# A change to a kernel

A Trainium2 kernel in raw Bass. Each change is traced through the code before it is run; then its result is given, and at the end why.

## The inputs

From the reference program:

~~~python
D_MODEL = 2048
BATCH = 1
SEQ = 256
DEPTH = 1
CHUNK = 64
D_MIX = D_MODEL
D_LRU = D_MIX // 2
D_CONV = D_MIX - D_LRU
LRU_HEADS = 16
LRU_HEAD_DIM = D_LRU // LRU_HEADS
LRU_C = 8.0
LRU_CONV_W = 4
CONF_GROUPS = 16
CONF_CONV_W = 31
N_GROUPS = 4
EXPERTS_PER_GROUP = 8
TOP_K = 2
D_EXPERT = D_MODEL // 4
LN_EPS = 1e-5
DN_ALPHA = (2 * DEPTH) ** 0.25
DN_BETA = (8 * DEPTH) ** -0.25
kernel_name = "hymba_rglru_conformer_hiermoe_deepnorm"
_drawn_inputs = setup_inputs
def setup_inputs(seed: int = 0) -> dict:
    key = jax.random.key(seed)
    ks = jax.random.split(key, 32)
    f32 = jnp.float32
    L = DEPTH
    G, E, F = N_GROUPS, EXPERTS_PER_GROUP, D_EXPERT
    def nrm(k, shape, scale):
        return jax.random.normal(k, shape, f32) * scale
    u = jax.random.uniform(ks[10], (L, D_LRU), f32, 0.9, 0.999)
    s = u ** (1.0 / LRU_C)
    return {
        "x": nrm(ks[0], (BATCH, SEQ, D_MODEL), 1.0),
        "ln_in_g": 1.0 + nrm(ks[1], (D_MODEL,), 0.02),
        "ln_in_b": nrm(ks[2], (D_MODEL,), 0.02),
        "w_in": nrm(ks[3], (L, D_MODEL, 2 * D_LRU + 2 * D_CONV), D_MODEL ** -0.5),
        "lru_conv_w": nrm(ks[4], (L, LRU_CONV_W, D_LRU), LRU_CONV_W ** -0.5),
        "lru_conv_b": nrm(ks[5], (L, D_LRU), 0.02),
        "lru_w_a": nrm(ks[6], (L, LRU_HEADS, LRU_HEAD_DIM, LRU_HEAD_DIM), LRU_HEAD_DIM ** -0.5),
        "lru_b_a": nrm(ks[7], (L, D_LRU), 0.02),
        "lru_w_x": nrm(ks[8], (L, LRU_HEADS, LRU_HEAD_DIM, LRU_HEAD_DIM), LRU_HEAD_DIM ** -0.5),
        "lru_b_x": nrm(ks[9], (L, D_LRU), 0.02),
        "lru_lambda": jnp.log(s) - jnp.log1p(-s),
        "conf_conv_w": nrm(ks[11], (L, CONF_CONV_W, D_CONV), CONF_CONV_W ** -0.5),
        "conf_conv_b": nrm(ks[12], (L, D_CONV), 0.02),
        "conf_ln_g": 1.0 + nrm(ks[13], (L, D_CONV), 0.02),
        "conf_ln_b": nrm(ks[14], (L, D_CONV), 0.02),
        "w_out": nrm(ks[15], (L, D_MIX, D_MODEL), D_MIX ** -0.5 * DN_BETA),
        "ln1_g": 1.0 + nrm(ks[16], (L, D_MODEL), 0.02),
        "ln1_b": nrm(ks[17], (L, D_MODEL), 0.02),
        "router_group_w": nrm(ks[18], (L, D_MODEL, G), D_MODEL ** -0.5),
        "router_group_b": nrm(ks[19], (L, G), 0.01),
        "router_expert_w": nrm(ks[20], (L, D_MODEL, G * E), D_MODEL ** -0.5),
        "router_expert_b": nrm(ks[21], (L, G * E), 0.01),
        "exp_w_gate": nrm(ks[22], (L, G, E, D_MODEL, F), D_MODEL ** -0.5),
        "exp_w_up": nrm(ks[23], (L, G, E, D_MODEL, F), D_MODEL ** -0.5),
        "exp_w_down": nrm(ks[24], (L, G, E, F, D_MODEL), F ** -0.5 * DN_BETA),
        "ln2_g": 1.0 + nrm(ks[25], (L, D_MODEL), 0.02),
        "ln2_b": nrm(ks[26], (L, D_MODEL), 0.02),
    }
def setup_inputs(seed=0):
    import zlib
    import numpy as np
    out = dict(_drawn_inputs(seed))
    spreads = {}
    factors = {'lru_b_a': 64.0,
     'lru_b_x': 64.0,
     'conf_conv_b': 4.98,
     'conf_ln_g': 7.349,
     'conf_ln_b': 20.042,
     'router_group_b': 21.624,
     'router_expert_b': 24.625,
     'ln2_g': 20.393,
     'ln2_b': 21.606,
     'lru_conv_b': 3.896}
    for name, (base, spread) in spreads.items():
        noise = np.random.default_rng([zlib.crc32(name.encode()), seed]).standard_normal(out[name].shape)
        drawn = base * np.exp(spread * noise) if base else spread * noise
        out[name] = __import__('jax').numpy.asarray(drawn.astype(out[name].dtype))
    for name, factor in factors.items():
        out[name] = (out[name] * factor).astype(out[name].dtype)
    return out
~~~

## The kernel

This version passes the check below. Parts that the changes do not touch are left out, as marked.

~~~python
from contextlib import ExitStack
import concourse.bass as bass
from concourse import mybir
D = 2048
SEQ = 256
P = 128
TT = SEQ // P
KD = D // P
HALF = D // 2
CT = HALF // P
LRU_TAPS = 4
CONF_TAPS = 31
HEAD = 64
GROUPS = 4
PER_GROUP = 8
EXPERTS = GROUPS * PER_GROUP
F = D // 4
SLOTS = 64
BLOCKS = SEQ // SLOTS
ITEMS = (2 * SEQ - 1) // (SLOTS + 1)
ALPHA = 2.0 ** 0.25
EPS = 1e-5
LRU_C = 8.0
RING = 8
SLOT = 4096
MIX_SLOTS = 4
RAW = 2
PART = SLOT // 2
CHUNK = SLOT // KD
PAIRS = HALF // CHUNK
OUT_CHUNKS = D // CHUNK
GU_PIECES = 4
DOWN_PIECES = 2
KP = KD // GU_PIECES
PAIR = 2 * (GU_PIECES + DOWN_PIECES)
UNROLL = 2
BODY = UNROLL * PAIR
TURNS = BODY // RING
NPAIRS = EXPERTS // 2
LOOPS = NPAIRS // UNROLL
QUARTERS = 4
ROUNDS = 8
END_BANKS = (3, 0, 2)
ITEM_PIECES = GU_PIECES + DOWN_PIECES
VEC_COLS = 896
LAST_SLOT = 6
N_G0, N_B0, N_G1, N_B1 = (i * KD for i in range(4))
ROWS_N = 4 * KD
R_LCW = 0
R_LCB = R_LCW + LRU_TAPS * CT
R_BA, R_BX, R_LAM = R_LCB + CT, R_LCB + 2 * CT, R_LCB + 3 * CT
R_CCB, R_CLG, R_CLB = R_LCB + 4 * CT, R_LCB + 5 * CT, R_LCB + 6 * CT
ROWS_A = R_LCB + 7 * CT
R_CCW = ROWS_A
TAP_ROWS = CONF_TAPS * CT
IN_ORDER = [("value", 0), ("gate", 0), ("value", 1), ("gate", 1), ("x", 0), ("g", 0), ("value", 2), ("gate", 2),
            ("value", 3), ("gate", 3), ("x", 1), ("g", 1), ("x", 2), ("x", 3), ("g", 2), ("g", 3)]
QUARTER_OF = {"x": 0, "g": 1, "value": 2, "gate": 3}
def build(nc, io, out):
# ... lines 60 to 62 left out
    ALU = mybir.AluOpType
    ACT = mybir.ActivationFunctionType
    AX = mybir.AxisListType
    ctx = ExitStack()
    with ctx:
        def sb(name, shape, dt=f32):
            return ctx.enter_context(nc.sbuf_tensor(name, shape, dt))
        def sem(name):
            return ctx.enter_context(nc.semaphore(name))
        with ExitStack() as mixers:
            def early(name, shape, dt=f32):
                return mixers.enter_context(nc.sbuf_tensor(name, shape, dt))
# ... lines 75 to 84 left out
        rows = sb("rows", [P, TT, D])
        ident = sb("ident", [P, P])
        mean_w = sb("mean_w", [P, P])
        before = sb("before", [P, P])
# ... lines 89 to 93 left out
        stats = sb("stats", [P, TT, 8, 6])
# ... lines 95 to 108 left out
        psum = ctx.enter_context(nc.psum_tensor("psum", [P, 8, 512], f32))
# ... lines 110 to 117 left out
        part_hi = act_hi[:, :].rearrange("p (k t) -> p k t", k=KD)
        part_lo = act_lo[:, :].rearrange("p (k t) -> p k t", k=KD)
        used = [0]
        def tmp(*shape):
# ... lines 122 to 127 left out
            v = scratch[:, a:a + n]
            if len(shape) == 2:
                return v.rearrange("p (a b) -> p a b", a=shape[0])
            if len(shape) == 3:
                return v.rearrange("p (a b c) -> p a b c", a=shape[0], b=shape[1])
            return v
# ... lines 134 to 149 left out
        gelu = tmp(2, 2, SEQ)
        r_gate, i_gate, a_dec, a_sq, a_th, drive, state = (tmp(2, SEQ) for _ in range(7))
        xg = turned[:, 0:KD * P].rearrange("p (k s) -> p k s", k=KD)
        pick = turned[:, 2048:2304].rearrange("p (t s) -> p t s", t=TT)
        pick_w = turned[:, 2304:2560].rearrange("p (t s) -> p t s", t=TT)
        place = turned[:, 2560:3072].rearrange("p (a t) -> p a t", a=2)
        sig = turned[:, 3072:3328]
        hid = turned[:, 3328:3840].rearrange("p (a f) -> p a f", a=2)
        y_sb = scaling[:, 0:2048].rearrange("p (n c) -> p n c", n=4)
        hid_t = scaling[:, 2048:2560].rearrange("p (a c s) -> p a c s", a=2, c=2)
        x_here = [sem(f"x_here{t}") for t in range(TT)]
        params_here = sem("params_here")
        gates_here = sem("gates_here")
        gain_here = [sem(f"gain_here{i}") for i in range(3)]
        chunk_here = [sem(f"chunk_here{s}") for s in range(RAW)]
        arrived = [sem(f"arrived{s}") for s in range(RING)]
        consts = sem("consts")
        zeroed = sem("zeroed")
        params_turned = sem("params_turned")
        chan_ready = sem("chan_ready")
        vec = sem("vec")
        sca = sem("sca")
        var_ready = sem("var_ready")
        root_ready = sem("root_ready")
        norm_ready = sem("norm_ready")
        norm_here = sem("norm_here")
        norm_turned = sem("norm_turned")
        norm_p_ready = sem("norm_p_ready")
        logits_t = sem("logits_t")
        logits_copied = sem("logits_copied")
        h_turned = sem("h_turned")
        ht_act = sem("ht_act")
        ht_vec = sem("ht_vec")
        hi_act = sem("hi_act")
        hi_vec = sem("hi_vec")
        h_lo_ready = sem("h_lo_ready")
        w_hi_ready = sem("w_hi_ready")
        w_lo_ready = sem("w_lo_ready")
        w_used = sem("w_used")
        mix_hi = sem("mix_hi")
        mix_lo = sem("mix_lo")
        conf_sig_ready = sem("conf_sig_ready")
        glu_ready = sem("glu_ready")
        conv_ready = sem("conv_ready")
        mean_ready = sem("mean_ready")
        centred = sem("centred")
        square_ready = sem("square_ready")
        cvar_ready = sem("cvar_ready")
        conf_root = sem("conf_root")
        conf_normed = sem("conf_normed")
        conf_done = sem("conf_done")
        rates_in = sem("rates_in")
        rates_exp = sem("rates_exp")
        rates_ready = sem("rates_ready")
        lru_in_ready = sem("lru_in_ready")
        gelu_ready = sem("gelu_ready")
        a_in_ready = sem("a_in_ready")
        gates_ready = sem("gates_ready")
        decays_ready = sem("decays_ready")
        gap_ready = sem("gap_ready")
        scale_ready = sem("scale_ready")
        lru_done = sem("lru_done")
        state_ready = sem("state_ready")
        out_taken = sem("out_taken")
        h2_gained = sem("h2_gained")
        h2_ready = sem("h2_ready")
        h2_turned = sem("h2_turned")
        h2t_act = sem("h2t_act")
        h2t_vec = sem("h2t_vec")
        logits_ready = sem("logits_ready")
        exps_in = sem("exps_in")
        exps_ready = sem("exps_ready")
        masks_ready = sem("masks_ready")
        ranks_ready = sem("ranks_ready")
        items_ready = sem("items_ready")
        onehot_ready = sem("onehot_ready")
        xg_gathered = sem("xg_gathered")
        xg_copied = sem("xg_copied")
        place_turned = sem("place_turned")
# ... lines 229 to 269 left out
        def chunk_no(q, i):
            return IN_ORDER.index((q, i))
        def chunk_bank(q, i):
            return psum[:, chunk_no(q, i) % 4, :].rearrange("p (a b) -> p a b", a=2)
        def bank_part(f):
            return slice(None), slice(4 * (f % 4), 4 * (f % 4) + 4), slice(f // 4 * P, (f // 4 + 1) * P)
        def raw_part(j):
            slot, b = raw_slot[j // 2 % RAW], j % 2
            return slot[:, :, b * P:(b + 1) * P] if j < 2 * len(IN_ORDER) else slot[:, b * CT:(b + 1) * CT, :]
        def split_part(w, j):
            return w[:, j % 2, :].rearrange("p (k c) -> p k c", k=KD if j < 2 * len(IN_ORDER) else CT)
        def gather_bank(n, q):
            return 4 + q if isinstance(n, int) and n == 0 else 0
        block = ctx.enter_context(nc.Block())
        @block.sync
        def _(sp):
            for t in range(TT):
                sp.dma_start(rows[:, t, :], x_v[t]).then_inc(x_here[t], 16)
            def load_chunk(i, src):
                if i >= RAW:
                    sp.wait_ge(w_lo_ready, 2 * (i - RAW) + 2)
                sp.dma_start(raw_slot[i % RAW], src).then_inc(chunk_here[i % RAW], 16)
# ... lines 292 to 297 left out
            def load(s, q, expert, down):
                if not down:
                    for w, src in enumerate((w_gate_v, w_up_v)):
                        sp.dma_start(gu_slot[s][:, w], src[bass.ds(expert, 1), q].rearrange(
                            "o p k f -> (o p) k f")).then_inc(arrived[s], 16)
                else:
                    for c in range(2):
                        sp.dma_start(down_slot[s][:, c], w_down_v[bass.ds(expert, 1), q, c].rearrange(
                            "o p d -> (o p) d")).then_inc(arrived[s], 16)
            def await_piece(n, j):
                pair, q = n + j // PAIR, j % PAIR
                if q < 2 * GU_PIECES:
                    sp.wait_ge(gu_used, pair * 2 * GU_PIECES + q + 1)
                elif q < 2 * GU_PIECES + 2:
                    sp.wait_ge(down_used, pair + 1)
                else:
                    sp.wait_ge(y_done, pair * 4 + 4)
            def load_body(g):
                for j in range(BODY):
                    s = j % RING
                    if isinstance(g, int) and g == 0 and j < RAW:
                        sp.wait_ge(w_lo_ready, 2 * (len(in_cols) + OUT_CHUNKS - RAW + s) + 2)
                    elif isinstance(g, int) and g == 0 and j < MIX_SLOTS:
                        sp.wait_ge(w_used, 2 * (len(in_cols) + OUT_CHUNKS))
                    elif isinstance(g, int) and g == 0 and j < RING:
                        sp.wait_ge(lru_done, PAIRS)
# ... lines 324 to 334 left out
            def load_item(i):
                expert = sp.value_load(items[0:1, 1, bass.ds(i, 1)], min_val=0, max_val=EXPERTS - 1)
                for q in range(ITEM_PIECES):
                    if isinstance(i, int):
                        await_piece((LOOPS - 1) * UNROLL, BODY - RING + q)
                    elif q == 0:
                        sp.wait_ge(i_down, i)
                    load(q, q % GU_PIECES, expert, q >= GU_PIECES)
# ... lines 343 to 353 left out
            for t, cols, part, n in ((0, slice(0, D), out_part, 1), (1, slice(0, VEC_COLS), out_part, 2),
                                     (1, slice(VEC_COLS, D), pool_part, 1)):
                sp.wait_ge(part, n)
                sp.dma_start(out_v[t][:, cols], total[:, t, cols]).then_inc(stored, 16)
            sp.wait_ge(stored, 16 * 3)
        @block.gpsimd
        def _(pool):
# ... lines 361 to 395 left out
            def lower_w(j):
                pool.wait_ge(w_hi_ready, j + 1)
                nc.gpsimd.tensor_tensor(split_part(w_lo, j), raw_part(j), split_part(w_hi, j), ALU.subtract).then_inc(w_lo_ready, 1)
            lower_w(0)
            for f in range(0, 4 * TT, 2):
# ... lines 401 to 411 left out
            for t in range(TT):
                pool.wait_ge(norm_ready, TT + t + 1)
                pool.wait_ge(h2_turned, 4 * (t + 1))
                nc.gpsimd.tensor_tensor(rows[:, t, :], rows[:, t, :], gain1, ALU.mult).then_inc(h2_gained, 1)
            pool.wait_ge(h2_gained, TT)
            nc.gpsimd.tensor_tensor(rows[:, TT - 1, :], rows[:, TT - 1, :], shift1, ALU.add).then_inc(h2_ready, 1)
            for t in range(TT):
                pool.wait_ge(h2_ready, TT)
# ... lines 420 to 426 left out
            pool.wait_ge(pool_gained, 1)
            nc.gpsimd.tensor_tensor(rest, rest, shift2[:, VEC_COLS:], ALU.add).then_inc(pool_part, 1)
        @block.scalar
        def _(act):
            def load_rows(dst, name, r, n, done):
                src = io[name]
                src = src.rearrange("(c q) -> c q", q=P) if len(src.shape) == 1 else (
                    src.rearrange("l (c q) -> (l c) q", q=P) if len(src.shape) == 2 else
                    src.rearrange("l k (c q) -> (l k c) q", q=P))
                act.dma_start(dst[r:r + n, :], src).then_inc(done, 16)
            for name, r in (("ln_in_g", N_G0), ("ln_in_b", N_B0), ("ln1_g", N_G1), ("ln1_b", N_B1)):
                load_rows(raw_n, name, r, KD, norm_here)
# ... lines 439 to 449 left out
            def upper_w(j):
                if j % 2 == 0:
                    i = j // 2
                    act.wait_ge(chunk_here[i % RAW], 16 * (i // RAW + 1))
                if j >= 2:
                    act.wait_ge(w_used, j - 1)
                nc.scalar.copy(split_part(w_hi, j), raw_part(j)).then_inc(w_hi_ready, 1)
            act.wait_ge(norm_turned, 1)
            nc.scalar.copy(norm_p[:, :], psum[:, 3, 0:ROWS_N]).then_inc(norm_p_ready, 1)
            act.wait_ge(norm_p_ready, 1)
            def even_banks(dst, turned_sem, done, g, b, split=False):
                for f in range(0, 4 * TT, 2):
                    act.wait_ge(turned_sem, f + 1)
                    for k in range(4):
                        kk = 4 * (f % 4) + k
                        ins = nc.scalar.activation(dst[:, kk, (f // 4) * P:(f // 4 + 1) * P], psum[:, 4 + f % 4, k * P:(k + 1) * P],
                                                   ACT.Identity, bias=norm_p[:, b + kk:b + kk + 1],
                                                   scale=norm_p[:, g + kk:g + kk + 1])
                    ins.then_inc(done, 1)
                    if split:
                        act.wait_ge(done, f // 2 + 1)
                        part = bank_part(f)
                        nc.scalar.copy(part_hi[part], dst[part]).then_inc(hi_act, 1)
            upper_w(0)
            even_banks(h_in_t, h_turned, ht_act, N_G0, N_B0, split=True)
# ... lines 475 to 480 left out
            def conf_gate(i):
                act.wait_ge(w_used, 2 * chunk_no("gate", i) + 2)
                if i >= 2:
                    act.wait_ge(glu_ready, i - 1)
                nc.scalar.activation(conf_sig[:, i % 2], chunk_bank("gate", i), ACT.Sigmoid).then_inc(conf_sig_ready, 1)
            def lru_take(i):
                act.wait_ge(w_used, 2 * chunk_no("x", i) + 2)
                if i >= 2:
                    act.wait_ge(a_in_ready, i - 1)
                nc.scalar.copy(lru_in[:, i % 2, :, LRU_TAPS - 1:], chunk_bank("x", i)).then_inc(lru_in_ready, 1)
            def lru_gelu(i):
                act.wait_ge(w_used, 2 * chunk_no("g", i) + 2)
                if i >= 2:
                    act.wait_ge(lru_done, i - 1)
                nc.scalar.activation(gelu[:, i % 2], chunk_bank("g", i), ACT.Gelu_apprx_tanh).then_inc(gelu_ready, 1)
# ... lines 496 to 514 left out
            def lru_root(i):
                act.wait_ge(gap_ready, i + 1)
                nc.scalar.activation(a_th, a_sq, ACT.Sqrt).then_inc(scale_ready, 1)
            def conf_square(_):
                act.wait_ge(centred, 1)
                nc.scalar.activation(square, conv, ACT.Square).then_inc(square_ready, 1)
            def conf_deviation(_):
                act.wait_ge(cvar_ready, 1)
                nc.scalar.activation(conf_rstd, psum[:, 7, 0:SEQ], ACT.Sqrt, bias=eps[:, 0:1]).then_inc(conf_root, 1)
# ... lines 524 to 555 left out
            def take_quarter(n, q):
                act.wait_ge(xg_gathered, n * QUARTERS + q + 1)
                bank = gather_bank(n, q)
                nc.scalar.copy(xg[:, q * 4:(q + 1) * 4, :], psum[:, bank, :].rearrange(
                    "p (k s) -> p k s", k=4)).then_inc(xg_copied, 1)
            def take_place(n, parity):
                act.wait_ge(place_turned, n + 1)
                nc.scalar.copy(place[:, parity, :], psum[:, 2, 0:SEQ]).then_inc(place_copied, 1)
            def silu(n, e):
                act.wait_ge(gu_used, (n * 2 + e + 1) * GU_PIECES)
                nc.scalar.activation(sig, psum[:, 1, 0:F // 2], ACT.Silu).then_inc(silu_done, 1)
            def take_hid(n, e):
                act.wait_ge(hid_turned, n * 2 + e + 1)
                nc.scalar.copy(hid_t[:, e], psum[:, 2, 0:2 * P].rearrange("p (c s) -> p c s", c=2)).then_inc(hid_copied, 1)
# ... lines 570 to 615 left out
        def _(dve):
            steps = [0]
            def step(ins):
                steps[0] += 1
                ins.then_inc(vec, 1)
                return steps[0]
            def link(ins):
                dve.wait_ge(vec, step(ins))
            V = nc.vector
            def moments_of(t, src, pieces, width):
                for i in range(pieces):
                    link(V.bn_stats(out=stats[:, t, i, :], in_=src[:, t, i * width:(i + 1) * width]))
                aggregate(t, pieces)
            def aggregate(t, pieces):
                V.bn_aggr(out=moments[:, t, :], in_=stats[:, t, 0:pieces, :].rearrange("p a b -> p (a b)")).then_inc(var_ready, 1)
            def standardise(t, n, src):
                dve.wait_ge(root_ready, n)
                link(V.reciprocal(rstd[:, t:t + 1], rstd[:, t:t + 1]))
                return V.tensor_scalar(out=src[:, t, :], in0=src[:, t, :], scalar1=moments[:, t, 0:1],
                                       scalar2=rstd[:, t:t + 1], op0=ALU.subtract, op1=ALU.mult)
# ... lines 636 to 638 left out
            for t in range(TT):
                standardise(t, t + 1, rows).then_inc(norm_ready, 1)
            def odd_banks(dst, turned_sem, done, g, b, split=False):
                for f in range(1, 4 * TT, 2):
                    dve.wait_ge(turned_sem, f + 1)
                    for k in range(4):
                        kk = 4 * (f % 4) + k
                        ins = V.tensor_scalar(out=dst[:, kk, (f // 4) * P:(f // 4 + 1) * P], in0=psum[:, 4 + f % 4, k * P:(k + 1) * P],
                                              scalar1=norm_p[:, g + kk:g + kk + 1], scalar2=norm_p[:, b + kk:b + kk + 1],
                                              op0=ALU.mult, op1=ALU.add)
                    ins.then_inc(done, 1)
                    if split:
                        dve.wait_ge(done, f // 2 + 1)
                        part = bank_part(f)
                        V.tensor_copy(part_hi[part], dst[part]).then_inc(hi_vec, 1)
            dve.wait_ge(norm_p_ready, 1)
            odd_banks(h_in_t, h_turned, ht_vec, N_G0, N_B0, split=True)
# ... lines 656 to 662 left out
            for t in range(TT):
                m = step(V.tensor_tensor(rows[:, t, :], rows[:, t, :], gain0, ALU.mult))
            dve.wait_ge(vec, m)
            for t in range(TT):
                m = step(V.tensor_tensor(rows[:, t, :], rows[:, t, :], shift0, ALU.add))
            dve.wait_ge(vec, m)
            lam = chan[:, R_LAM:R_LAM + CT]
            dve.wait_ge(chan_ready, 1)
# ... lines 671 to 687 left out
            def taps(dst, src, w_row, b_row, n, i):
                for k in range(n):
                    for c in range(2):
# ... lines 691 to 695 left out
                        else:
                            dve.wait_ge(vec, m - 1)
                            m = step(V.scalar_tensor_tensor(out=dst[c], in0=src[:, c, k:k + SEQ], scalar=w, in1=dst[c],
                                                            op0=ALU.mult, op1=ALU.add))
                return m
            dve.wait_ge(consts, 2)
            def conf_conv(i):
                dve.wait_ge(conf_sig_ready, i + 1)
                V.tensor_tensor(glu[:, i % 2, :, CONF_TAPS - 1:], conf_sig[:, i % 2], chunk_bank("value", i), ALU.mult).then_inc(glu_ready, 1)
                dve.wait_ge(glu_ready, i + 1)
                return taps([conv[:, 2 * i + c] for c in range(2)], glu[:, i % 2], R_CCW, R_CCB, CONF_TAPS, i)
            def lru_conv(i):
                dve.wait_ge(lru_in_ready, i + 1)
                b = i % 2
                m = taps([a_in[:, b, c] for c in range(2)], lru_in[:, b], R_LCW, R_LCB, LRU_TAPS - 1, i)
                for c in range(2):
                    cc = 2 * i + c
                    k = LRU_TAPS - 1
                    dve.wait_ge(vec, m - 1 + c)
                    ins = V.scalar_tensor_tensor(out=a_in[:, b, c], in0=lru_in[:, b, c, k:k + SEQ],
                                                 scalar=chan[:, R_LCW + k * CT + cc:R_LCW + k * CT + cc + 1],
                                                 in1=a_in[:, b, c], op0=ALU.mult, op1=ALU.add)
                ins.then_inc(a_in_ready, 1)
            def lru_drive(i):
                b = i % 2
                dve.wait_ge(decays_ready, i + 1)
                dve.wait_ge(a_in_ready, i + 1)
                V.scalar_tensor_tensor(out=a_sq, in0=a_sq, scalar=1.0, in1=a_th, op0=ALU.add, op1=ALU.mult).then_inc(gap_ready, 1)
                link(V.tensor_tensor(drive, i_gate, a_in[:, b], ALU.mult))
            def lru_back(i):
                b = i % 2
                dve.wait_ge(scale_ready, i + 1)
                link(V.tensor_tensor(drive, drive, a_th, ALU.mult))
                for c in range(2):
                    ins = V.tensor_tensor_scan(out=state[:, c], data0=a_dec[:, c], data1=drive[:, c], initial=0.0,
                                               op0=ALU.mult, op1=ALU.add)
                ins.then_inc(state_ready, 1)
                dve.wait_ge(state_ready, i + 1)
                dve.wait_ge(gelu_ready, i + 1)
                V.tensor_tensor(mix_t[:, 2 * i:2 * i + 2, :], state, gelu[:, b], ALU.mult).then_inc(lru_done, 1)
            def split_mix(first, n):
                part = (slice(None), slice(first, first + n))
                V.tensor_copy(part_hi[part], mix_t[part]).then_inc(mix_hi, 1)
                dve.wait_ge(mix_hi, mix_parts[0] + 1)
                mix_parts[0] += 1
                V.tensor_tensor(part_lo[part], mix_t[part], part_hi[part], ALU.subtract).then_inc(mix_lo, 1)
            mix_parts = [0]
            conf_conv(0)
            conf_conv(1)
            lru_conv(0)
            conf_conv(2)
            lru_drive(0)
            lru_conv(1)
            lru_back(0)
            m = conf_conv(3)
            dve.wait_ge(vec, m)
            V.tensor_copy(decay[:, 0, 0:1], conv[:, CT - 1, 0:1]).then_inc(conv_ready, 1)
            lru_conv(2)
            lru_drive(1)
            lru_back(1)
            dve.wait_ge(mean_ready, 1)
            for c in range(CT):
                ins = V.tensor_tensor(conv[:, c], conv[:, c], psum[:, 6, 0:SEQ], ALU.subtract)
            ins.then_inc(centred, 1)
            lru_drive(2)
            lru_conv(3)
            lru_back(2)
            dve.wait_ge(conf_root, 1)
            dve.wait_ge(centred, 1)
            link(V.reciprocal(conf_rstd, conf_rstd))
            for c in range(CT):
                ins = V.tensor_tensor(conv[:, c], conv[:, c], conf_rstd, ALU.mult)
            ins.then_inc(conf_normed, 1)
            lru_drive(3)
            lru_back(3)
            dve.wait_ge(w_used, 2 * len(IN_ORDER))
            dve.wait_ge(lru_done, PAIRS)
            split_mix(0, CT)
            dve.wait_ge(conf_done, 1)
            split_mix(CT, CT)
            for n in range(OUT_CHUNKS):
                cols = slice(n * CHUNK, (n + 1) * CHUNK)
                dve.wait_ge(w_used, 2 * (len(IN_ORDER) + n) + 2)
                V.scalar_tensor_tensor(out=rows[:, :, cols], in0=rows[:, :, cols], scalar=ALPHA,
                                       in1=psum[:, 2 * (n % 4):2 * (n % 4) + 2, 0:CHUNK],
                                       op0=ALU.mult, op1=ALU.add).then_inc(out_taken, 1)
                dve.wait_ge(out_taken, n + 1)
                for t in range(TT):
                    m = step(V.bn_stats(out=stats[:, t, n, :], in_=rows[:, t, cols]))
            dve.wait_ge(vec, m)
            for t in range(TT):
                aggregate(t, 8)
            for t in range(TT):
                standardise(t, TT + t + 1, rows).then_inc(norm_ready, 1)
            odd_banks(h_t, h2_turned, h2t_vec, N_G1, N_B1)
            big = 1e30
            at = [EXPERTS]
            def small(*shape):
                n = 1
                for s in shape:
                    n *= s
                a = at[0]
                at[0] = a + n
                assert at[0] <= 470
                v = rt[:, a:a + n]
                if len(shape) == 2:
                    return v.rearrange("p (a b) -> p a b", a=shape[0])
                return v
            number = rt[:, 0:EXPERTS]
            logits = small(TT, GROUPS + EXPERTS)
            top_g = small(TT, 1)
            cand = small(TT, EXPERTS)
            first = small(TT, 1)
            group = small(TT, GROUPS)
            top1 = small(TT, 1)
            top2 = small(TT, 1)
            hot1 = small(TT, EXPERTS)
            hot2 = small(TT, EXPERTS)
            count = small(EXPERTS)[0:1]
            exp_in = rt[:, 470:480].rearrange("p (a b) -> p a b", a=TT)
            exp_out = rt[:, 480:490].rearrange("p (a b) -> p a b", a=TT)
            prob = rt[:, 490:492].rearrange("p (a b) -> p a b", a=TT)
            q1 = rt[:, 492:494].rearrange("p (a b) -> p a b", a=TT)
            q2 = rt[:, 494:496].rearrange("p (a b) -> p a b", a=TT)
            le = logits[:, :, GROUPS:]
            def wide(v, n):
                return v.to_broadcast([P, TT, n])
            def pick_first(dst, src, top, n):
                link(V.tensor_tensor(dst, src, wide(top, n), ALU.is_equal))
                for t in range(TT):
                    m = step(V.scalar_tensor_tensor(out=cand[:, t, 0:n], in0=number[:, 0:n], scalar=-64.0, in1=dst[:, t],
                                                    op0=ALU.add, op1=ALU.mult))
                dve.wait_ge(vec, m)
                link(V.tensor_reduce(out=first, in_=cand[:, :, 0:n], axis=AX.X, op=ALU.min))
                link(V.tensor_tensor(dst, cand[:, :, 0:n], wide(first, n), ALU.is_equal))
            dve.wait_ge(gain_here[1], 32)
            dve.wait_ge(h2_gained, 1)
            V.tensor_tensor(rows[:, 0, :], rows[:, 0, :], shift1, ALU.add).then_inc(h2_ready, 1)
            dve.wait_ge(gates_here, 16 * 8)
            dve.wait_ge(logits_ready, 1)
            link(V.tensor_tensor(logits, psum[:, 2:2 + TT, 0:GROUPS + EXPERTS],
                                 router_b[:, :].unsqueeze(1).to_broadcast([P, TT, GROUPS + EXPERTS]), ALU.add))
            link(V.tensor_reduce(out=top_g, in_=logits[:, :, 0:GROUPS], axis=AX.X, op=ALU.max))
            link(V.tensor_tensor(exp_in[:, :, 0:GROUPS], logits[:, :, 0:GROUPS], wide(top_g, GROUPS), ALU.subtract))
            pick_first(group, logits[:, :, 0:GROUPS], top_g, GROUPS)
            link(V.tensor_scalar(out=group, in0=group, scalar1=-1.0, scalar2=big, op0=ALU.add, op1=ALU.mult))
            for t in range(TT):
                m = step(V.tensor_tensor(le[:, t].rearrange("p (g e) -> p g e", g=GROUPS),
                                         le[:, t].rearrange("p (g e) -> p g e", g=GROUPS),
                                         group[:, t].unsqueeze(2).to_broadcast([P, GROUPS, PER_GROUP]), ALU.add))
            dve.wait_ge(vec, m)
            link(V.tensor_reduce(out=top1, in_=le, axis=AX.X, op=ALU.max))
            pick_first(hot1, le, top1, EXPERTS)
            link(V.scalar_tensor_tensor(out=le, in0=hot1, scalar=-2 * big, in1=le, op0=ALU.mult, op1=ALU.add))
            link(V.tensor_reduce(out=top2, in_=le, axis=AX.X, op=ALU.max))
            V.tensor_tensor(exp_in[:, :, GROUPS:], top2, top1, ALU.subtract).then_inc(exps_in, 1)
            pick_first(hot2, le, top2, EXPERTS)
            V.tensor_tensor(mask, hot2, hot1, ALU.add).then_inc(masks_ready, 1)
            dve.wait_ge(exps_ready, 1)
            link(V.tensor_reduce(out=prob, in_=exp_out[:, :, 0:GROUPS], axis=AX.X, op=ALU.add))
            link(V.reciprocal(prob, prob))
            link(V.tensor_scalar(out=q1, in0=exp_out[:, :, GROUPS:], scalar1=1.0, scalar2=None, op0=ALU.add))
            link(V.reciprocal(q1, q1))
            link(V.tensor_tensor(q2, q1, exp_out[:, :, GROUPS:], ALU.mult))
# ... lines 860 to 868 left out
            def one_hots(e_cols, w_cols, ids):
                for out_, cols in ((pick, e_cols), (pick_w, w_cols)):
                    for t in range(TT):
                        for e, column in enumerate(cols):
                            kw = dict(scalar2=None) if out_ is pick else dict(scalar2=weight[:, t, column], op1=ALU.mult)
                            ins = V.tensor_scalar(out=out_[:, t, e * SLOTS:(e + 1) * SLOTS], in0=ids, scalar1=rank[:, t, column],
                                                  op0=ALU.is_equal, **kw)
                    ins.then_inc(onehot_ready, 1)
            def pair_hots(n):
                cols = [slice(e, e + 1) if isinstance(n, int) and n == 0 else bass.ds(2 * n + e, 1) for e in range(2)]
                one_hots(cols, cols, slot_id[:, 0, :])
            def item_hots(i):
                expert = dve.value_load(items[0:1, 1, bass.ds(i, 1)], min_val=0, max_val=EXPERTS - 1)
                block_no = dve.value_load(items[0:1, 2, bass.ds(i, 1)], min_val=0, max_val=BLOCKS - 1)
                column = bass.ds(expert, 1)
                one_hots([column], [column, column], slot_id[:, bass.ds(block_no, 1), :].rearrange("p o s -> p (o s)"))
            def add_round(n, r, bank=3, stat=False):
                t, q = r // 4, r % 4
                dve.wait_ge(scattered, n * ROUNDS + r + 1)
                dst = total[:, t, q * 512:(q + 1) * 512]
                V.tensor_tensor(dst, dst, psum[:, bank, :], ALU.add).then_inc(added, 1)
                if stat:
                    dve.wait_ge(added, n * ROUNDS + r + 1)
                    V.bn_stats(out=stats[:, t, q, :], in_=dst).then_inc(stat_done, 1)
            def hidden(n, e):
                dve.wait_ge(silu_done, n * 2 + e + 1)
                V.tensor_tensor(hid[:, e], sig, psum[:, 1, F // 2:F], ALU.mult).then_inc(hid_ready, 1)
            def body(g, first=False, last=False):
                for u in range(UNROLL):
# ... lines 898 to 904 left out
                    for e in range(2):
                        for r in range(4):
                            if r == 3:
                                hidden(n, e)
                            if adds:
                                add_round(n - 1, 4 * e + r)
            dve.wait_ge(vec, steps[0])
            pair_hots(0)
            link(V.tensor_copy(count, psum[0:1, 3, 0:EXPERTS]))
            for b in range(1, BLOCKS):
                m = step(V.tensor_scalar(out=flags[:, 0, :].rearrange("p (e b) -> p e b", b=3)[:, :, b - 1:b],
                                         in0=count.unsqueeze(2), scalar1=SLOTS * b + 0.5, scalar2=None,
                                         op0=ALU.is_gt))
            dve.wait_ge(vec, m)
            link(V.tensor_tensor_scan(out=flags[:, 1, :], data0=ones[0:1, 0:3 * EXPERTS], data1=flags[:, 0, :], initial=0.0,
                                      op0=ALU.mult, op1=ALU.add))
            link(V.tensor_tensor(flags[:, 1, :], flags[:, 1, :], flags[:, 0, :], ALU.mult))
            for i in range(ITEMS + 1):
# ... lines 923 to 937 left out
            def item(i):
# ... lines 939 to 943 left out
                for r in range(4):
                    t, half = r // 2, r % 2
                    dve.wait_ge(i_scattered, i * 4 + r + 1)
                    dst = total[:, t, :].rearrange("p (b h c) -> p b h c", b=2, h=2)[:, :, half, :]
                    bank = 6 - 2 * (r % 2)
                    V.tensor_tensor(dst, dst, psum[:, bank:bank + 2, :], ALU.add).then_inc(i_added, 1)
                    dve.wait_ge(i_added, i * 4 + r + 1)
                    for b in range(2):
                        V.bn_stats(out=stats[:, t, 2 * b + half, :], in_=dst[:, b, :]).then_inc(stat_done, 1)
            with dve.If(n_items > 0):
                item(0)
            with dve.If(n_items > 1):
                with dve.Fori(1, ITEMS) as i:
                    with dve.If(n_items > i):
                        item(i)
            V.tensor_copy(count[:, 0:1], count[:, 0:1]).then_inc(last_step, 1)
            dve.wait_ge(last_step, 1)
            for t in range(TT):
                aggregate(t, 4)
            dve.wait_ge(gain_here[2], 32)
            dve.wait_ge(root_ready, 3 * TT)
            V.reciprocal(rstd[:, :], rstd[:, :]).then_inc(rstd_ready, 1)
            dve.wait_ge(rstd_ready, 1)
            V.scalar_tensor_tensor(out=offset[:, :], in0=moments[:, TT - 1, 0:1], scalar=-1.0, in1=rstd[:, TT - 1:TT],
                                   op0=ALU.mult, op1=ALU.mult).then_inc(rstd_ready, 1)
            for t, cols in ((0, slice(0, D)), (1, slice(0, VEC_COLS))):
                V.scalar_tensor_tensor(out=total[:, t, cols], in0=total[:, t, cols], scalar=moments[:, t, 0:1],
                                       in1=gain2[:, cols], op0=ALU.subtract, op1=ALU.mult).then_inc(gained, 1)
                dve.wait_ge(gained, t + 1)
                V.scalar_tensor_tensor(out=total[:, t, cols], in0=total[:, t, cols], scalar=rstd[:, t:t + 1],
                                       in1=shift2[:, cols], op0=ALU.mult, op1=ALU.add).then_inc(out_part, 1)
        @block.tensor
        def _(pe):
            def mm(dst, lhs, rhs, first, last):
                return nc.tensor.matmul(dst, lhs, rhs, start=first, stop=last)
            pe.wait_ge(consts, 1)
            pe.wait_ge(norm_here, 16 * 4)
            nc.tensor.transpose(psum[:, 3, 0:ROWS_N], raw_n[:, :], ident[0:ROWS_N, 0:ROWS_N]).then_inc(norm_turned, 1)
            def turn_rows(ready, base, done):
                for f in range(8):
                    if f % 4 == 0:
                        pe.wait_ge(ready, base + f // 4 + 1)
                    if f >= 4:
                        if f % 2 == 0:
                            pe.wait_ge(ht_act if done is h_turned else h2t_act, (f - 4) // 2 + 1)
                        else:
                            pe.wait_ge(ht_vec if done is h_turned else h2t_vec, (f - 4) // 2 + 1)
                    for k in range(4):
                        kk = 4 * (f % 4) + k
                        ins = nc.tensor.transpose(psum[:, 4 + f % 4, k * P:(k + 1) * P],
                                                  rows[:, f // 4, kk * P:(kk + 1) * P], ident[:, :])
                    ins.then_inc(done, 1)
            turn_rows(norm_ready, 0, h_turned)
            pe.wait_ge(params_here, 16 * 10)
            pe.wait_ge(ht_vec, 4)
            nc.tensor.transpose(psum[:, 7, 0:ROWS_A], raw_a[0:ROWS_A, :], ident[0:ROWS_A, 0:ROWS_A])
            nc.tensor.transpose(psum[:, 7, ROWS_A:ROWS_A + P], raw_t[:, 0, :], ident[:, :])
            n = TAP_ROWS - P
            nc.tensor.transpose(psum[:, 7, ROWS_A + P:ROWS_A + TAP_ROWS], raw_t[0:n, 1, :], ident[0:n, 0:n]).then_inc(params_turned, 1)
            pe.wait_ge(hi_act, 4)
            pe.wait_ge(hi_vec, 4)
            def project(i):
                if i >= 4:
                    q, j = IN_ORDER[i - 4]
                    pe.wait_ge({"value": glu_ready, "gate": conf_sig_ready, "x": lru_in_ready, "g": gelu_ready}[q], j + 1)
                for c in range(2):
                    j = 2 * i + c
                    pe.wait_ge(w_hi_ready, j + 1)
                    for n, (w, part) in enumerate(((w_hi, part_hi), (w_hi, part_lo), (w_lo, part_hi))):
                        if n == 1 and j == 0:
                            pe.wait_ge(h_lo_ready, 2)
                        if n == 2:
                            pe.wait_ge(w_lo_ready, j + 1)
                        for k in range(KD):
                            ins = mm(psum[:, i % 4, c * SEQ:(c + 1) * SEQ], split_part(w, j)[:, k, :], part[:, k, :],
                                     n == 0 and k == 0, n == 2 and k == KD - 1)
                    ins.then_inc(w_used, 1)
            def lru_gates(i):
                pe.wait_ge(a_in_ready, i + 1)
                if i >= 1:
                    pe.wait_ge(decays_ready, i)
                for bank, w in ((4, w_a), (5, w_x)):
                    for c in range(2):
                        ins = mm(psum[:, bank, c * SEQ:(c + 1) * SEQ], w[:, 2 * i + c, :], a_in[:, i % 2, c], True, True)
                ins.then_inc(gates_ready, 1)
            def channel_mean(bank, src):
                for c in range(CT):
                    ins = mm(psum[:, bank, 0:SEQ], mean_w[:, :], src[:, c], c == 0, c == CT - 1)
                return ins
            for i, (q, j) in enumerate(IN_ORDER):
                project(i)
                if (q, j) == ("gate", 2):
                    pe.wait_ge(gates_here, 16 * 8)
                    lru_gates(0)
                elif (q, j) == ("g", 1):
                    lru_gates(1)
                elif (q, j) == ("x", 3):
                    lru_gates(2)
                    pe.wait_ge(conv_ready, 1)
                    channel_mean(6, conv).then_inc(mean_ready, 1)
                elif (q, j) == ("g", 2):
                    pe.wait_ge(square_ready, 1)
                    channel_mean(7, square).then_inc(cvar_ready, 1)
                    lru_gates(3)
            for n in range(OUT_CHUNKS):
                i = len(in_cols) + n
                if n >= 4:
                    pe.wait_ge(out_taken, n - 3)
                elif n == 0:
                    pe.wait_ge(lru_in_ready, PAIRS)
                elif n == 1:
                    pe.wait_ge(gelu_ready, PAIRS)
                elif n == 2:
                    pe.wait_ge(decays_ready, PAIRS)
                else:
                    pe.wait_ge(conf_root, 1)
                for b in range(2):
                    j = 2 * i + b
                    pe.wait_ge(w_hi_ready, j + 1)
                    pe.wait_ge(mix_hi, b + 1)
                    for m, (part, w) in enumerate(((part_hi, w_hi), (part_lo, w_hi), (part_hi, w_lo))):
                        if m == 1:
                            pe.wait_ge(mix_lo, b + 1)
                        if m == 2:
                            pe.wait_ge(w_lo_ready, j + 1)
                        for t in range(TT):
                            for k in range(CT):
                                ins = mm(psum[:, 2 * (n % 4) + t, 0:CHUNK], part[:, b * CT + k, t * P:(t + 1) * P],
                                         split_part(w, j)[:, k, :], b == 0 and m == 0 and k == 0,
                                         b == 1 and m == 2 and k == CT - 1)
                    ins.then_inc(w_used, 1)
            n = GROUPS + EXPERTS
            turn_rows(norm_ready, TT, h2_turned)
            for k in range(KD):
                if k % 4 == 0:
                    pe.wait_ge(h2t_vec if k // 4 % 2 else h2t_act, k // 8 + 3)
                for t in range(TT):
                    ins = mm(psum[t * SLOTS:t * SLOTS + n, t, 0:P], router_w[:, k, :], h_t[:, k, t * P:(t + 1) * P], k == 0, k == KD - 1)
            ins.then_inc(logits_t, 1)
            pe.wait_ge(logits_copied, 1)
            for t in range(TT):
                at = slice(t * SLOTS, t * SLOTS + n)
                ins = nc.tensor.transpose(psum[:, 2 + t, 0:n], router_t[at, :], ident[at, at])
            ins.then_inc(logits_ready, 1)
            pe.wait_ge(masks_ready, 1)
            mm(psum[:, 0, 0:EXPERTS], before[:, :], mask[:, 0], True, True)
            mm(psum[:, 0, EXPERTS:2 * EXPERTS], before[:, :], mask[:, 1], True, False)
            mm(psum[:, 0, EXPERTS:2 * EXPERTS], ones[:, :], mask[:, 0], False, True)
            mm(psum[:, 3, 0:EXPERTS], ones[:, :], mask[:, 0], True, False)
            mm(psum[:, 3, 0:EXPERTS], ones[:, :], mask[:, 1], False, True).then_inc(ranks_ready, 1)
            def gather(n, q):
                if q == 0:
                    pe.wait_ge(onehot_ready, 2 * n + 1)
                bank = gather_bank(n, q)
                if isinstance(n, int) and n == 0:
                    pe.wait_ge(h2_ready, TT)
                else:
                    pe.wait_ge(xg_copied, n * QUARTERS + q)
                for k in range(4):
                    kk = 4 * q + k
                    for t in range(TT):
                        ins = mm(psum[:, bank, k * P:(k + 1) * P], rows[:, t, kk * P:(kk + 1) * P], pick[:, t, :], t == 0, t == TT - 1)
                ins.then_inc(xg_gathered, 1)
            def turn_place(n):
                pe.wait_ge(onehot_ready, 2 * n + 2)
                for t in range(TT):
                    ins = nc.tensor.transpose(psum[:, 2, t * P:(t + 1) * P], pick_w[:, t, :], ident[:, :])
                ins.then_inc(place_turned, 1)
            def scatter_round(n, r, parity, bank=3):
                if r < 4:
                    pe.wait_ge(y_copied, n * 4 + r + 1)
                t, q = r // 4, r % 4
                mm(psum[:, bank, :], place[:, parity, t * P:(t + 1) * P], y_sb[:, q, :], True, True).then_inc(scattered, 1)
            def turn_hid(n, e):
                pe.wait_ge(hid_ready, n * 2 + e + 1)
                for c in range(2):
                    ins = nc.tensor.transpose(psum[:, 2, c * P:(c + 1) * P], hid[:, e, c * P:(c + 1) * P], ident[:, :])
                ins.then_inc(hid_turned, 1)
            def gate_up(slot, k, kk, bank, cols):
                for b in range(2):
                    ins = mm(psum[b * SLOTS:(b + 1) * SLOTS, bank, :], xg[:, kk, cols],
                             gu_slot[slot][:, :, k, b * F // 2:(b + 1) * F // 2], kk == 0, kk == KD - 1)
                return ins
            def body(g, first=False):
                for u in range(UNROLL):
                    n = g * UNROLL + u
                    scatters = not (first and u == 0)
                    def here(q):
                        j = u * PAIR + q
                        s = j % RING
                        pe.wait_ge(arrived[s], g * TURNS * 32 + 32 * (j // RING + 1))
                        return s
                    starts = first and u == 0
                    if starts:
                        gather(0, 0)
                    else:
                        pe.wait_ge(xg_copied, (n + 1) * QUARTERS)
                    for e in range(2):
# ... lines 1142 to 1169 left out
                        def down(c, i):
                            for e in range(2):
                                ins = mm(psum[e * SLOTS:(e + 1) * SLOTS, 4 + i, :], hid_t[:, e, c, q * SLOTS:(q + 1) * SLOTS],
                                         down_slot[s[e]][:, c, i * 512:(i + 1) * 512], q == 0 and c == 0, q == 1 and c == 1)
                            return ins
# ... lines 1175 to 1194 left out
            def item_gate_up(i, q):
                pe.wait_ge(arrived[q], i * 32 + 32 * LOOPS * TURNS + 32)
                for k in range(KP):
                    ins = gate_up(q, k, q * KP + k, 1, slice(0, SLOTS))
                if q == GU_PIECES - 1:
                    ins.then_inc(i_gu, 1)
# ... lines 1201 to 1247 left out
INPUTS = ["x", "ln_in_g", "ln_in_b", "w_in", "lru_conv_w", "lru_conv_b", "lru_w_a", "lru_b_a", "lru_w_x", "lru_b_x",
# ... lines 1249 to 1251 left out
def kernel(**inputs):
# ... lines 1253 to 1257 left out
    for name in INPUTS:
        a = np.ascontiguousarray(inputs[name])
        arrays[f"in_{name}"] = a
        io[name] = nc.dram_tensor(f"in_{name}", a.shape, mybir.dt.from_np(a.dtype), kind="ExternalInput").ap()
    out = nc.dram_tensor("out_0", (1, SEQ, D), mybir.dt.float32, kind="ExternalOutput").ap()
# ... lines 1263 to 1266 left out
~~~

## The check

Each version is built for the chip and then run in the instruction-level simulator with its race detector on. The run must end, and the outputs must be finite and agree with the reference within bounds. A version can fail by a data race, a semaphore race, a deadlock, NaN or inf, wrong values, a read of memory that it has not written, or a refusal by the build. The simulator fills memory that was never written with NaN and refuses most reads of bytes that still belong to an earlier tile. The race detector takes semaphore waits and drains, with what follows from them, as order. Queue order serves between TensorE's matmuls and transposes, except in the row-tile case below; on another engine it does not order a compute instruction's write after an earlier compute instruction's read, whatever the distance. It also counts as data races, when nothing orders them, two engines on one PSUM bank and 32-partition quadrant, reads included; two matmuls from different row tiles of one tiling mode into one bank and quadrant; and two Pool instructions in which different Q7 cores both read or both write the same 16 partitions, the cores being counted from each operand's start partition. A wait on an engine's compute instruction covers its earlier compute instructions. Most reads of SBUF or PSUM bytes last written under another tensor's name are refused, padding included.

## Change 1, to the kernel above

~~~diff
--- before.py
+++ after.py
@@ -186,6 +186,7 @@
         w_hi_ready = sem("w_hi_ready")
         w_lo_ready = sem("w_lo_ready")
         w_used = sem("w_used")
+        tile_done = sem("tile_done")
         mix_hi = sem("mix_hi")
         mix_lo = sem("mix_lo")
         conf_sig_ready = sem("conf_sig_ready")
@@ -773,7 +774,7 @@
             split_mix(0, CT)
             dve.wait_ge(conf_done, 1)
             split_mix(CT, CT)
-            for n in range(OUT_CHUNKS):
+            for n in range(OUT_CHUNKS - 1):
                 cols = slice(n * CHUNK, (n + 1) * CHUNK)
                 dve.wait_ge(w_used, 2 * (len(IN_ORDER) + n) + 2)
                 V.scalar_tensor_tensor(out=rows[:, :, cols], in0=rows[:, :, cols], scalar=ALPHA,
@@ -782,10 +783,18 @@
                 dve.wait_ge(out_taken, n + 1)
                 for t in range(TT):
                     m = step(V.bn_stats(out=stats[:, t, n, :], in_=rows[:, t, cols]))
-            dve.wait_ge(vec, m)
-            for t in range(TT):
+            n = OUT_CHUNKS - 1
+            cols = slice(n * CHUNK, (n + 1) * CHUNK)
+            for t in range(TT):
+                if t == 0:
+                    dve.wait_ge(tile_done, 1)
+                else:
+                    dve.wait_ge(w_used, 2 * (len(IN_ORDER) + OUT_CHUNKS))
+                V.scalar_tensor_tensor(out=rows[:, t, cols], in0=rows[:, t, cols], scalar=ALPHA,
+                                       in1=psum[:, 2 * (n % 4) + t, 0:CHUNK], op0=ALU.mult, op1=ALU.add).then_inc(out_taken, 1)
+                dve.wait_ge(out_taken, n + t + 1)
+                link(V.bn_stats(out=stats[:, t, n, :], in_=rows[:, t, cols]))
                 aggregate(t, 8)
-            for t in range(TT):
                 standardise(t, TT + t + 1, rows).then_inc(norm_ready, 1)
             odd_banks(h_t, h2_turned, h2t_vec, N_G1, N_B1)
             big = 1e30
@@ -983,6 +992,8 @@
                 for f in range(8):
                     if f % 4 == 0:
                         pe.wait_ge(ready, base + f // 4 + 1)
+                    if f == 3 and done is h2_turned:
+                        pe.wait_ge(out_taken, OUT_CHUNKS + 1)
                     if f >= 4:
                         if f % 2 == 0:
                             pe.wait_ge(ht_act if done is h_turned else h2t_act, (f - 4) // 2 + 1)
@@ -1061,16 +1072,22 @@
                     j = 2 * i + b
                     pe.wait_ge(w_hi_ready, j + 1)
                     pe.wait_ge(mix_hi, b + 1)
-                    for m, (part, w) in enumerate(((part_hi, w_hi), (part_lo, w_hi), (part_hi, w_lo))):
+                    products = ((part_hi, w_hi), (part_lo, w_hi), (part_hi, w_lo))
+                    steps = [(m, t) for m in range(3) for t in range(TT)]
+                    if n == OUT_CHUNKS - 1 and b == 1:
+                        steps.sort(key=lambda step: step[1])
+                    for m, t in steps:
+                        part, w = products[m]
                         if m == 1:
                             pe.wait_ge(mix_lo, b + 1)
                         if m == 2:
                             pe.wait_ge(w_lo_ready, j + 1)
-                        for t in range(TT):
-                            for k in range(CT):
-                                ins = mm(psum[:, 2 * (n % 4) + t, 0:CHUNK], part[:, b * CT + k, t * P:(t + 1) * P],
-                                         split_part(w, j)[:, k, :], b == 0 and m == 0 and k == 0,
-                                         b == 1 and m == 2 and k == CT - 1)
+                        for k in range(CT):
+                            ins = mm(psum[:, 2 * (n % 4) + t, 0:CHUNK], part[:, b * CT + k, t * P:(t + 1) * P],
+                                     split_part(w, j)[:, k, :], b == 0 and m == 0 and k == 0,
+                                     b == 1 and m == 2 and k == CT - 1)
+                        if (m, t) != steps[-1] and m == 2 and n == OUT_CHUNKS - 1 and b == 1:
+                            ins.then_inc(tile_done, 1)
                     ins.then_inc(w_used, 1)
             n = GROUPS + EXPERTS
             turn_rows(norm_ready, TT, h2_turned)
~~~

### Trace

1. Hunks in order.
 - Semaphores: `tile_done` is added.
 - Vector chunk loop: shortened to `range(OUT_CHUNKS - 1)`.
 - Vector tail: chunk 7 is taken per tile. It touches rows, PSUM banks 6 and 7, stats, moments, rstd, `out_taken`, `vec`, `var_ready`, `root_ready` and `norm_ready`.
 - `turn_rows`: at f == 3 of the second use, a wait `out_taken >= OUT_CHUNKS + 1` is added.
 - Output projection on TensorE: the (m, t) loops become a `steps` list, sorted by t for the last half-chunk, with one increment of `tile_done`.

2. Constants. SLOT is 4096 and KD is 16, so CHUNK is 256. OUT_CHUNKS is 8, TT is 2 and len(IN_ORDER) is 16. For n = 7 the banks are 2*(7%4)+t, that is 6 for t=0 and 7 for t=1.

3. Does the new list keep the product order elsewhere? `[(m, t) for m in range(3) for t in range(TT)]` gives (0,0),(0,1),(1,0),(1,1),(2,0),(2,1), the old nesting. The waits for m==1 and m==2 are now repeated for each t at unchanged values, which is harmless. For n=0 and n=3 nothing differs. The increment needs n == 7 and b == 1, so no other chunk touches `tile_done`.

4. Last half-chunk. The stable sort gives (0,0),(1,0),(2,0),(0,1),(1,1),(2,1). Bank 6 receives all its b=1 products, 24 matmuls, first. Start is true only for b==0, m==0, k==0, so no bits are cleared in b=1. Stop falls at m==2, k==7 for each bank. Each bank holds one accumulation group, so zero regions do not mix. The sum for each tile still has all six product sets. Values are unchanged.

5. Where does `tile_done` fire? `(m, t) != steps[-1] and m == 2` holds for (2,0) only, since steps[-1] is (2,1). `ins` is then the last k of tile 0 and gets one increment. After the loop `ins` is the last of (2,1) and gets `w_used`, reaching 2*24 = 48. No instruction gets two increments. The Trainium skill states that matmuls complete in program order, so `tile_done` 1 covers every write to bank 6.

6. Vector, t=0. `dve.wait_ge(tile_done, 1)` precedes the read of `psum[:, 6, 0:256]`. TensorE meanwhile writes bank 7. Is this a collision? The PSUM rule is per bank and quadrant, and 6 is not 7. The operands are 2-D, [128,256], with one PSUM input and SBUF output, legal for this engine. `out_taken` goes from 7 to 8, and the wait is n+t+1 = 8. The statistics write `stats[:, 0, 7, :]`.

7. Is the aggregate ordered after all eight statistics? The old `dve.wait_ge(vec, m)` is removed. In its place `link` waits for the newest `vec` count, whose instruction is issued after those of chunks 0 to 6. That wait covers the earlier ones, for tile 0 and again for tile 1. It also orders writes of moments after older reads.

8. Standardise t=0: waits root_ready 3, reciprocates rstd column 0 with a link, then rewrites rows[:, 0, :]. Its rows inputs were covered by `out_taken` 8, and the statistics reads by the link. moments[:, 0] is read after the root, which the scalar engine computes after the variance. norm_ready becomes 3.

9. Can this deadlock? Formerly var_ready reached 4 before any wait on root_ready; now root_ready 3 is needed with var_ready at 3. The scalar engine's wait for the roots is in omitted lines. The printed side counts roots one per tile, in both norms: `standardise(t, t + 1, rows)` and `TT + t + 1`. That is consistent with per-tile waits but does not prove it. This stays an unseen dependence; no printed line forms a cycle.

10. Vector, t=1: waits w_used 48, reads bank 7, raises `out_taken` to 9 and waits for n+t+1 = 9. Statistics are linked, aggregate gives var_ready 4, and standardise waits root_ready 4. rows[:, 1], moments column 1 and rstd column 1 are disjoint from tile 0's possibly unfinished standardise. norm_ready becomes 4.

11. TensorE transposes now begin at norm_ready 3, before tile 1 is taken. f=0 and f=1 write banks 4 and 5. Their last readers were chunk 6, `out_taken` 7, which precedes norm_ready 3. f=2 writes bank 6, whose reader raised 8, also before it. f=3 writes bank 7, which the t=1 read may still be using. The line `pe.wait_ge(out_taken, OUT_CHUNKS + 1)` waits for 9, exactly that read. `done is h2_turned` keeps the first use out.

12. Does that wait close a cycle? `out_taken` 9 needs w_used 48, already issued on TensorE, and the vector engine past standardise 0. Neither needs a transpose. f=4 waits norm_ready 4 and h2t_act 1; f=5 waits h2t_vec 1. The vector engine reaches `odd_banks` only after both standardises, while f=1 is already turned. Progress holds provided the scalar engine takes its second root before its even banks; that order is also omitted, though h_t cannot be needed by the vector tail.

13. Scalar reads of banks 4 and 6 while the vector engine reads bank 7: different banks. Writes into h_t start only after h2_turned 1, issued on TensorE behind all projection matmuls, so a buffer shared with matmul operands would be free of those reads.

14. Pool: for t=0 it needs norm_ready 3 and h2_turned 4. The latter covers all the transposes reading rows[:, 0]; the vector's rewrite is covered by the former. Its multiply touches row tile 0 only, while the vector touches tile 1. For t=1 it needs 4 and 8. Closed.

15. Other users of `out_taken`: TensorE waits n-3, at most 4 at n=7, under unchanged increments 1 to 4. All increments come from one queue and each is waited for before the next, so no threshold has two possible sources. `tile_done` has one increment and one wait. Names: `steps` on TensorE is in its own function; `m` and `t` are reset before their later uses.

16. Forecast. The riskiest new access is the f=3 transpose into bank 7 against the t=1 vector read, closed by the wait for `out_taken` 9. The early read of bank 6 is closed by `tile_done`. The remaining doubt is how the omitted scalar lines wait on `var_ready`; a joint wait would hang, but the per-tile root counts point otherwise. The version should pass.

Verdict before the run: it passes the check (chance of passing: 85 in 100).

### Result

The version passed the check.

## Why change 1 passed

A near version failed with a data race:

~~~text
PsumBankConflict: PSUM bank conflict (core 0): PE WRITE(psum) and the earlier DVE READ(psum) both use PSUM bank 7, partitions 0-31, and nothing orders them: the earlier instruction is DVE instruction #417 and engine PE is only synchronized with DVE instructions through #416.
[cut]
~~~

From that version to this one:

~~~diff
--- before.py
+++ after.py
@@ -791,6 +791,7 @@
                 else:
                     dve.wait_ge(w_used, 2 * (len(IN_ORDER) + OUT_CHUNKS))
-                link(V.scalar_tensor_tensor(out=rows[:, t, cols], in0=rows[:, t, cols], scalar=ALPHA,
-                                            in1=psum[:, 2 * (n % 4) + t, 0:CHUNK], op0=ALU.mult, op1=ALU.add))
+                V.scalar_tensor_tensor(out=rows[:, t, cols], in0=rows[:, t, cols], scalar=ALPHA,
+                                       in1=psum[:, 2 * (n % 4) + t, 0:CHUNK], op0=ALU.mult, op1=ALU.add).then_inc(out_taken, 1)
+                dve.wait_ge(out_taken, n + t + 1)
                 link(V.bn_stats(out=stats[:, t, n, :], in_=rows[:, t, cols]))
                 aggregate(t, 8)
@@ -992,4 +993,6 @@
                     if f % 4 == 0:
                         pe.wait_ge(ready, base + f // 4 + 1)
+                    if f == 3 and done is h2_turned:
+                        pe.wait_ge(out_taken, OUT_CHUNKS + 1)
                     if f >= 4:
                         if f % 2 == 0:
~~~

Bank 7 could most easily have broken. The last chunk's tile 1 sum lies there (`2 * (n % 4) + t` = 7), and the second `turn_rows` writes it at `f == 3`, through `psum[:, 4 + f % 4, ...]`. The transposes now start at `norm_ready` 3, which tile 0's `standardise` raises before the vector engine issues its tile 1 read. TensorE's next waits, at `f == 4`, come too late.

`pe.wait_ge(out_taken, OUT_CHUNKS + 1)` waits for 9: 7 chunks, then one increment per tile. The ninth is on the instruction that reads bank 7.

The near version put both last reads under `link`, so `out_taken` stopped at 7, and it had no wait at `f == 3`. Its message fits: a PE write against DVE read #417 in bank 7, with PE synchronized only through #416. Likely #416 is tile 0's `standardise` and #417 the tile 1 read; the message does not name them.

The kernel before the change took both banks in one instruction before either `norm_ready`, so `norm_ready` 3 already covered it.

The deciding rule, that two engines on one PSUM bank and quadrant need an order, is in the message and in the Trainium skill's PSUM page, which reports a hardware error for it. Bank 6 is held by `tile_done` for the read and by `norm_ready` 3 for the later transpose.

The trace in hindsight. The forecast was right. Step 11 decided it: it found that transposes start before tile 1 is taken, and closed bank 7 with the wait for 9. Steps 4 to 6 closed the early read of bank 6. Steps 9 and 12 left open how the omitted scalar lines wait on `var_ready` and when the second root is taken; the pass settles that these do not hang. Step 13's remark on a shared buffer was conditional and rested on left-out declarations.

To carry over. When a whole-chunk PSUM read is split per tile and a consumer is released after the first tile, check every bank that consumer writes before its next wait against the reads of the later tile, and find a wait that covers that read, such as one on a semaphore raised by it or by a later compute instruction of its engine.
